# A change to a kernel

A Trainium2 kernel in Tile. Each change is traced through the code before it is run; then its result is given, and at the end why.

## The inputs

From the reference program:

~~~python
D_MODEL = 1024
BATCH = 1
SEQ = 256
DEPTH = 1
D_MIX = D_MODEL
D_A = D_MIX // 2
D_B = D_MIX - D_A
HEAD_CH = 64
N_HEADS_A = D_A // HEAD_CH
N_HEADS_B = D_B // HEAD_CH
CONV_A_WIDTH = 3
CONV_B_WIDTH = 31
D_IN = 3 * D_A + 2 * D_B
N_GROUPS = 4
EXPERTS_PER_GROUP = 8
N_EXPERTS = N_GROUPS * EXPERTS_PER_GROUP
TOP_K_IN_GROUP = 2
D_EXPERT = D_MODEL // 2
EPS = 1e-6
kernel_name = "hybrid_shortconv_conformer_hmoe_encoder"
_drawn_inputs = setup_inputs
def setup_inputs(seed: int = 0) -> dict:
    key = jax.random.key(seed)
    ks = jax.random.split(key, 20)
    f32 = jnp.float32
    nrm = lambda k, shape, scale: jax.random.normal(k, shape, f32) * scale
    L = DEPTH
    return {
        "x": jax.random.normal(ks[0], (BATCH, SEQ, D_MODEL), f32),
        "norm_mix_g": 1.0 + nrm(ks[1], (L, D_MODEL), 0.02),
        "w_in": nrm(ks[2], (L, D_MODEL, D_IN), D_MODEL ** -0.5),
        "conv_a_w": nrm(ks[3], (L, CONV_A_WIDTH, D_A), CONV_A_WIDTH ** -0.5),
        "conv_b_w": nrm(ks[4], (L, CONV_B_WIDTH, D_B), CONV_B_WIDTH ** -0.5),
        "conv_b_bias": nrm(ks[5], (L, D_B), 0.02),
        "ln_b_g": 1.0 + nrm(ks[6], (L, D_B), 0.02),
        "ln_b_b": nrm(ks[7], (L, D_B), 0.02),
        "beta_a": 1.0 + nrm(ks[8], (L, D_A), 0.02),
        "beta_b": 1.0 + nrm(ks[9], (L, D_B), 0.02),
        "w_out": nrm(ks[10], (L, D_MIX, D_MODEL), D_MIX ** -0.5),
        "norm_ffn_g": 1.0 + nrm(ks[11], (L, D_MODEL), 0.02),
        "w_route_group": nrm(ks[12], (L, D_MODEL, N_GROUPS), D_MODEL ** -0.5),
        "b_route_group": nrm(ks[13], (L, N_GROUPS), 0.01),
        "w_route_expert": nrm(ks[14], (L, D_MODEL, N_EXPERTS), D_MODEL ** -0.5),
        "b_route_expert": nrm(ks[15], (L, N_EXPERTS), 0.01),
        "w1": nrm(ks[16], (L, N_EXPERTS, D_MODEL, D_EXPERT), D_MODEL ** -0.5),
        "w3": nrm(ks[17], (L, N_EXPERTS, D_MODEL, D_EXPERT), D_MODEL ** -0.5),
        "w2": nrm(ks[18], (L, N_EXPERTS, D_EXPERT, D_MODEL), D_EXPERT ** -0.5),
        "norm_final_g": 1.0 + nrm(ks[19], (D_MODEL,), 0.02),
    }
def setup_inputs(seed=0):
    import zlib
    import numpy as np
    out = dict(_drawn_inputs(seed))
    spreads = {}
    factors = {'ln_b_g': 3.265,
     'ln_b_b': 3.61,
     'beta_a': 3.465,
     'beta_b': 3.23,
     'norm_ffn_g': 2.863,
     'b_route_group': 8.0,
     'b_route_expert': 4.232,
     'norm_final_g': 2.838}
    for name, (base, spread) in spreads.items():
        noise = np.random.default_rng([zlib.crc32(name.encode()), seed]).standard_normal(out[name].shape)
        drawn = base * np.exp(spread * noise) if base else spread * noise
        out[name] = __import__('jax').numpy.asarray(drawn.astype(out[name].dtype))
    for name, factor in factors.items():
        out[name] = (out[name] * factor).astype(out[name].dtype)
    return out
~~~

## The kernel

This version passes the check below. Parts that the changes do not touch are left out, as marked.

~~~python
from contextlib import ExitStack
import concourse.bass as bass
import concourse.tile as tile
from concourse import mybir
from concourse.bass import ds
from concourse.masks import make_identity
from concourse._compat import with_exitstack
FT = mybir.dt.float32
FR = mybir.dt.float32r
BF = mybir.dt.bfloat16
I32 = mybir.dt.int32
U32 = mybir.dt.uint32
AF = mybir.ActivationFunctionType
OP = mybir.AluOpType
AX = mybir.AxisListType
PSUM = bass.MemoryType.PSUM
P = 128
T = 256
D = 1024
KD = D // P
CM = 512
NB = CM // P
E_ALL = 32
GRP = 4
EPG = E_ALL // GRP
F = 512
KF = F // P
CAP = 64
EPS = 1e-6
NEG = -1e30
BIG = 1024.0
RING = 22
WA, WB = 3, 31
HALO = (WB - 1) // 2
@with_exitstack
def encoder_kernel(ctx, tc, x, norm_mix_g, w_in, conv_a_w, conv_b_w, conv_b_bias, ln_b_g, ln_b_b,
# ... lines 37 to 39 left out
    PE, V, S, G = nc.tensor, nc.vector, nc.scalar, nc.gpsimd
    ring = ctx.enter_context(tc.tile_pool(name="ring", bufs=1))
    cst = ctx.enter_context(tc.tile_pool(name="cst", bufs=1))
    pacc = ctx.enter_context(tc.tile_pool(name="pacc", bufs=1, space=PSUM))
    ps = ctx.enter_context(tc.tile_pool(name="ps", bufs=2, space=PSUM))
    mixctx = ExitStack()
    mx = mixctx.enter_context(tc.tile_pool(name="mx", bufs=1))
    ctx.enter_context(tc.manual_schedule())
    stream = []
    w_in_v = w_in[0].rearrange("(p k) c -> p k c", k=KD)
    COL = {"i": 0, "b": 1, "c": 2, "v": 3, "g": 4}
# ... lines 51 to 54 left out
    for name in "cib":
        c0 = COL[name] * CM
        for h in range(2):
            stream.append((("in", name, h), w_in_v[:, 4 * h:4 * h + 4, c0:c0 + CM]))
    w_out_v = w_out[0].rearrange("(b p) d -> p b d", p=P)
    for j in range(4):
        stream.append((("out", j), w_out_v[:, 2 * j:2 * j + 2, :]))
    w1_v = w1[0].rearrange("e (p k) f -> e p k f", k=KD)
    w3_v = w3[0].rearrange("e (p k) f -> e p k f", k=KD)
    w2_v = w2[0].rearrange("e (p k) d -> e p k d", k=KF)
    NP = E_ALL // 2
    W = {"w1": (w1_v, 4), "w3": (w3_v, 4), "w2": (w2_v, 2)}
    seq = [(pr, nm) for pr in range(NP - 2) for nm in ("w1", "w3", "w2")]
    seq += [(pr, nm) for pr in (NP - 2, NP - 1) for nm in ("w1", "w3")] + [(NP - 2, "w2")]
    for pr, nm in seq:
        wv, n = W[nm]
        for h in range(2):
            for e in (2 * pr, 2 * pr + 1):
                stream.append(((nm, e, h), wv[e][:, n * h:n * (h + 1), :]))
    for c, c0, n in ((0, 0, 512), (1, 512, 256), (2, 768, 256)):
        for e in (E_ALL - 2, E_ALL - 1):
            stream.append((("w2", e, c), w2_v[e][:, :, c0:c0 + n]))
    tiles, owner = {}, {}
    free = [(0, n) for n in range(RING)]
    order, halves = [1000], {}
    nxt = [0]
    def slot(key, dt=FT, name="wt"):
        free.sort()
        owner[key] = free.pop(0)[1]
        return ring.tile([P, 2048], dt, name=name, tag=f"w{owner[key]}")
    def done(*keys, rank=None):
        for key in keys:
            order[0] += 1
            free.append((rank or order[0], owner.pop(key)))
    def both(*keys):
        return [(w, key) for key in keys for w in ("hi", "lo")]
    def fill(upto=None, spare=0):
        while nxt[0] < (len(stream) if upto is None else upto):
            key, src = stream[nxt[0]]
            if key[2:] == (2,):
                tv = halves[key[1]][:, 1]
            elif len(free) <= spare:
                break
            elif src.shape[2] == 256 and key[0] == "w2":
                halves[key[1]] = slot(key).rearrange("p (h a b) -> p h a b", h=2, a=KF)
                tv = halves[key[1]][:, 0]
            else:
                tv = slot(key).rearrange("p (a b) -> p a b", a=src.shape[1])
            nc.sync.dma_start(out=tv, in_=src)
            tiles[key] = tv
            nxt[0] += 1
    NPR = WB + WA + 5
    R_B, R_A, R_BIAS, R_LG, R_LB, R_BA, R_BB = 0, WB, WB + WA, WB + WA + 1, WB + WA + 2, WB + WA + 3, WB + WA + 4
    vb = mx.tile([P, NB, T], FT, name="vb")
# ... lines 109 to 115 left out
    g1 = cst.tile([P, KD], FT, name="g1")
    S.dma_start(out=g1, in_=norm_mix_g.rearrange("o (p k) -> (o p) k", k=KD))
    S.dma_start(out=prow[0:WB], in_=conv_b_w[0])
    S.dma_start(out=prow[R_A:R_A + WA], in_=conv_a_w[0])
    S.dma_start(out=prow[R_BA:R_BA + 1], in_=beta_a)
    S.dma_start(out=prow[R_BB:R_BB + 1], in_=beta_b)
    x1 = cst.tile([P, 2, D], FT, name="x1")
# ... lines 123 to 129 left out
    epst = cst.tile([P, 1], FT, name="epst")
    V.memset(epst, EPS)
    warm = cst.tile([P, 1], FT, name="warm")
    S.activation(warm, epst, AF.Sqrt)
    ident = cst.tile([P, P], FT, name="ident")
    make_identity(nc, ident)
    NR = 8 + E_ALL
    g2 = cst.tile([P, KD], FT, name="g2")
    g2r = mx.tile([KD, P], FT, name="g2r")
    wr = cst.tile([P, KD, NR], FT, name="wr")
    brow = cst.tile([1, NR], FT, name="brow")
    V.memset(wr[:, :, GRP:8], 0.0)
    V.memset(brow[:, GRP:8], NEG)
    fill(10)
    nc.sync.dma_start(out=g2, in_=norm_ffn_g.rearrange("o (p k) -> (o p) k", k=KD))
    gf8 = cst.tile([KD, P], FT, name="gf8")
# ... lines 146 to 148 left out
    nc.sync.dma_start(out=wr[:, :, 8:NR], in_=w_route_expert[0].rearrange("(k p) r -> p k r", k=KD))
    nc.sync.dma_start(out=brow[:, 0:GRP], in_=b_route_group)
    nc.sync.dma_start(out=brow[:, 8:NR], in_=b_route_expert)
    fill(14)
    onesd = cst.tile([P, P], FT, name="onesd")
    V.memset(onesd, 1.0 / CM)
    hsel = cst.tile([P, 2], FT, name="hsel")
    V.memset(hsel, 0.0)
    for a in range(2):
        V.memset(hsel[64 * a:64 * a + 64, a:a + 1], 1.0 / 64.0)
    onerow = cst.tile([1, P], FT, name="onerow")
    V.memset(onerow, 1.0)
    ones_bf = cst.tile([P, P], BF, name="ones_bf")
    V.memset(ones_bf, 1.0)
    tri = cst.tile([P, P], BF, name="tri")
# ... lines 164 to 166 left out
    iota = cst.tile([P, CAP], FT, name="iota")
    G.iota(iota, pattern=[[1, CAP]], base=0, channel_multiplier=0, allow_small_or_imprecise_dtypes=True)
    ioe = cst.tile([P, E_ALL], FT, name="ioe")
    G.iota(ioe, pattern=[[1, E_ALL]], base=0, channel_multiplier=0, allow_small_or_imprecise_dtypes=True)
    gid = cst.tile([P, GRP, EPG], FT, name="gid")
    G.iota(gid, pattern=[[1, GRP], [0, EPG]], base=0, channel_multiplier=0,
           allow_small_or_imprecise_dtypes=True)
    def acc_tiles():
        return [[pacc.tile([P, 512], FT, name=f"acc{a}{b}", tag=f"acc{a}{b}") for b in range(2)]
                for a in range(2)]
    ntmp = [0]
    def tmp():
        ntmp[0] += 1
        return s2[:, ntmp[0] % 8]
    hT = mx.tile([P, KD, T], FT, name="hT")
    ca, y, xT = hT[:, 0:NB], hT[:, NB:], hT
    ss = cst.tile([P, 2], FT, name="ss")
    r1 = cst.tile([P, 2], FT, name="r1")
    pt = [t for row in acc_tiles() for t in row]
    prb = ps.tile([P, T], FT, name="prb", tag="mm")
    for _ in range(14):
# ... lines 188 to 194 left out
    S.activation(r1, ss, AF.Sqrt, bias=epst, scale=1.0 / D)
    V.reciprocal(r1, r1)
    for h in range(2):
        PE.transpose(prb[:, h * P:(h + 1) * P], r1[:, h:h + 1].to_broadcast([P, P]), ident)
    S.copy(rb, prb)
    for k in range(KD):
        V.scalar_tensor_tensor(hT[:, k], pt[k // 2][:, (k % 2) * T:(k % 2) * T + T], g1[:, k:k + 1], rb,
                               op0=OP.mult, op1=OP.mult)
    G.memset(ub[:, :, 0:HALO], 0.0)
    G.memset(ub[:, :, T + HALO:], 0.0)
    for ua in uab:
        G.memset(ua[:, 0:1], 0.0)
        G.memset(ua[:, T + 1:], 0.0)
    xhi = slot("xhi", FR, "xhi").rearrange("p (k t) -> p k t", k=KD)
    xlo = slot("xlo", FR, "xlo").rearrange("p (k t) -> p k t", k=KD)
    hi, lo = {}, {}
    def split_hi(key):
        w = tiles[key]
        h_ = slot(("hi", key), FR, "whi").rearrange("p (a b) -> p a b", a=w.shape[1])
        S.copy(h_, w)
        hi[key] = h_
    def split_lo(key, rank, eng=G):
        w = tiles.pop(key)
        l_ = slot(("lo", key), FR, "wlo").rearrange("p (a b) -> p a b", a=w.shape[1])
        eng.tensor_tensor(l_, w, hi[key].bitcast(FT), op=OP.subtract)
        lo[key] = l_
        done(key, rank=rank)
    NPJ = [0]
    def proj(name, b, between=None):
        NPJ[0] += 1
        p = ps.tile([P, T], FT, name="pj", tag=("h", "mm")[NPJ[0] % 2])
        if name in "gv":
            n = [("in", name, b // 2)] * KD
            sl = [(k, slice(b % 2 * P, (b % 2 + 1) * P)) for k in range(KD)]
        else:
            n = [("in", name, k // 4) for k in range(KD)]
            sl = [(k % 4, slice(b * P, (b + 1) * P)) for k in range(KD)]
        if n[0] not in hi:
            for k in range(KD):
                PE.matmul(p, tiles[n[k]][:, sl[k][0], sl[k][1]], hT[:, k], start=(k == 0), stop=(k == KD - 1))
            return p
        for k in range(KD):
            w = hi[n[k]][:, sl[k][0], sl[k][1]]
            PE.matmul(p, w, xhi[:, k], start=(k == 0), stop=False)
            PE.matmul(p, w, xlo[:, k], start=False, stop=False)
        if between:
            between()
        for k in range(KD):
            PE.matmul(p, lo[n[k]][:, sl[k][0], sl[k][1]], xhi[:, k], start=False, stop=(k == KD - 1))
        return p
    cacc = [pacc.tile([P, 512], FT, name=f"ca{b}", tag=f"acc0{b}") for b in range(2)]
    ready = [False] * NB
    prm = cst.tile([P, NB, NPR], FT, name="prm")
    def conv_one(b):
        a = cacc[b % 2][:, (b // 2) * T:(b // 2) * T + T]
        w = lambda j: prm[:, b, R_B + j:R_B + j + 1]
        V.tensor_scalar(a, ub[:, b, 0:T], w(0), prm[:, b, R_BIAS:R_BIAS + 1], op0=OP.mult, op1=OP.add)
        yield
        for j in range(1, WB):
            V.scalar_tensor_tensor(vb[:, b] if j == WB - 1 else a, ub[:, b, j:j + T], w(j), a,
                                   op0=OP.mult, op1=OP.add)
            yield
# ... lines 257 to 270 left out
    def run_taps(n):
        for _ in range(n):
            if next(taps, False) is False:
                return
    def sig(p):
        sg = tmp()
        S.activation(sg, p, AF.Sigmoid)
        return sg
    def val(b, sg):
        p = proj("v", b)
        V.tensor_tensor(ub[:, b, HALO:HALO + T], p, sg, op=OP.mult)
        ready[b] = True
    G_, V_, C_, I_, B_ = [[("in", n, h) for h in range(2)] for n in "gvcib"]
    pgt = proj("g", 0)
    S.copy(xhi, hT)
    V.tensor_tensor(xlo, hT, xhi.bitcast(FT), op=OP.subtract)
    sg = sig(pgt)
    pp = ps.tile([P, NB, NPR], FT, name="pp", tag="mm")
    for b in range(NB):
        PE.transpose(pp[:, b, :], prow[:, b * P:(b + 1) * P], ident[:NPR, :NPR])
    V.tensor_copy(prm, pp)
    val(0, sg)
    split_hi(G_[1])
    split_lo(G_[1], 23)
    run_taps(13)
    pgt = proj("g", 1)
    split_hi(V_[1])
    sg = sig(pgt)
    split_lo(V_[1], 28)
    val(1, sg)
    done(G_[0], V_[0], rank=24)
    split_hi(C_[0])
    split_lo(C_[0], 32)
    run_taps(13)
    sg = sig(proj("g", 2))
    val(2, sg)
    split_hi(C_[1])
    split_lo(C_[1], 37)
    split_hi(I_[0])
    run_taps(13)
    sg = sig(proj("g", 3))
    val(3, sg)
    S.activation(warm, epst, AF.Sqrt)
    done(*both(G_[1], V_[1]), rank=35)
    split_lo(I_[0], 41)
# ... lines 316 to 319 left out
    fill(spare=3)
    uas = {}
    def a_in(b):
        ai = tmp()
        S.copy(ai, proj("i", b))
        ua = uab[b % 2]
        G.tensor_tensor(ua[:, 1:T + 1], ai, ca[:, b], op=OP.mult)
        uas[b] = ua
    def a_conv(b):
        ua = uas.pop(b)
        for j in range(WA):
            t = y[:, b] if j == 0 else tmp()
            S.mul(t, ua[:, j:j + T], prm[:, b, R_A + j:R_A + j + 1])
            if j:
                G.tensor_tensor(y[:, b], y[:, b], t, op=OP.add)
    def a_out(b, between=None):
        V.tensor_tensor(y[:, b], proj("b", b, between), y[:, b], op=OP.mult)
    hst, sqh = {}, {}
    def head_stat(g0, b, first):
        if first:
            if b == 0:
                hst[g0] = ps.tile([P, NB, 2, 2], FT, name="hs", tag="mm")
            sqh[b] = tmp()
            S.activation(sqh[b], y[:, g0 + b], AF.Square)
            return
        for n in (b, b + 1):
            for h in range(2):
                PE.matmul(hst[g0][:, n, h], sqh[n][:, h * P:(h + 1) * P], hsel, start=True, stop=True)
    def head_factor(g0, b0, n, copy):
        rs = mx.tile([P, NB, 2, 2], FT, name="rs", bufs=2)
        S.activation(rs[:, 0:n], hst[g0][:, b0:b0 + n], AF.Sqrt, bias=epst)
        V.reciprocal(rs[:, 0:n], rs[:, 0:n])
        out_ = []
        for b in range(n):
            rx = tmp().rearrange("p (h a c) -> p h a c", h=2, a=2)
            copy[b](rx, rs[:, b, :, :, None].to_broadcast([P, 2, 2, 64]))
            out_.append(rx)
        return out_
    def head_bcast(*rxs):
        p = ps.tile([P, 2, T], FT, name="hb", tag="h")
        for i, rx in enumerate(rxs):
            for h in range(2):
                PE.transpose(p[:, i, h * P:(h + 1) * P], rx[:, h].rearrange("p a b -> p (a b)"), ident)
        return [p[:, i] for i in range(len(rxs))]
    for b in range(NB):
        S.copy(ca[:, b], proj("c", b))
        if b == 0:
            split_hi(B_[1])
            split_lo(B_[1], 55)
    done(*both(*C_), rank=45)
    fill(spare=2)
    a_in(0)
    split_hi(("out", 2))
# ... lines 373 to 380 left out
    fill(spare=2)
    run_taps(94 - 39)
    ascale = {}
    def a_head(b, n):
        for i, r in enumerate(head_factor(0, b, n, [S.copy] * n)):
            ascale[b + i] = r
    def a_scale(b0):
        for b, p in zip((b0, b0 + 1), head_bcast(ascale[b0], ascale[b0 + 1])):
            t = tmp()
            S.mul(t, p, prm[:, b, R_BA:R_BA + 1])
            G.tensor_tensor(y[:, b], y[:, b], t, op=OP.mult)
    acc1 = [pacc.tile([P, 512], FT, name=f"acc1{b}", tag=f"acc1{b}") for b in range(2)]
    accs = [None, acc1]
    def oproj_a(blk, h, nh):
        w = tiles["out", blk // 2][:, blk % 2, nh * 512:(nh + 1) * 512]
        PE.matmul(accs[h][nh], y[:, blk, h * P:(h + 1) * P], w, start=(blk == 0), stop=False)
# ... lines 397 to 422 left out
    run_taps(200)
    done("s1")
    mu = ps.tile([P, T], FT, name="mu", tag="mm")
    for b in range(NB):
        PE.matmul(mu, onesd, vb[:, b], start=(b == 0), stop=(b == NB - 1))
    fill()
    accs[0] = [pacc.tile([P, 512], FT, name=f"acc0{b}", tag=f"acc0{b}") for b in range(2)]
    rest = [(2, 1, 0), (2, 1, 1), (3, 1, 0), (3, 1, 1)] + [(blk, 0, nh) for blk in range(NB) for nh in range(2)]
    def more(n):
        for _ in range(n):
            if rest:
                oproj_a(*rest.pop(0))
    va = [ps.tile([P, 1], FT, name="va", tag=("mm", "h")[h]) for h in range(2)]
    sqs = ca
    more(1)
    for b in range(NB):
        V.tensor_tensor(vb[:, b], vb[:, b], mu, op=OP.subtract)
        S.activation(sqs[:, b], vb[:, b], AF.Square)
        for h in range(2):
            PE.matmul(va[h], sqs[:, b, h * P:(h + 1) * P], onesd[:, 0:1], start=(b == 0), stop=(b == NB - 1))
    more(1)
    rv = mx.tile([P, 2], FT, name="rv")
    for h in range(2):
        S.activation(rv[:, h:h + 1], va[h], AF.Sqrt, bias=epst)
    S.activation(warm, epst, AF.Silu)
    V.reciprocal(rv, rv)
    prv = ps.tile([P, T], FT, name="prv", tag="mm")
    for h in range(2):
        PE.transpose(prv[:, h * P:(h + 1) * P], rv[:, h:h + 1].to_broadcast([P, P]), ident)
    more(2)
    hst[NB] = ps.tile([P, NB, 2, 2], FT, name="hs", tag="mm")
    for b in range(NB):
        V.tensor_tensor(vb[:, b], vb[:, b], prv, op=OP.mult)
        S.activation(vb[:, b], vb[:, b], AF.Silu, bias=prm[:, b, R_LB:R_LB + 1],
                     scale=prm[:, b, R_LG:R_LG + 1])
    S.activation(warm, epst, AF.Sqrt)
    for b in range(NB):
        sq = tmp()
# ... lines 461 to 475 left out
    fill()
    def oproj(blk, h, c0, n):
        o = accs[h][c0 // 512][:, c0 % 512:c0 % 512 + n]
        ts_ = slice(h * P, (h + 1) * P)
        cs = slice(c0, c0 + n)
        wh = hi["out", 2 + blk // 2][:, blk % 2, cs]
        wl = lo["out", 2 + blk // 2][:, blk % 2, cs]
        PE.matmul(o, yhi[:, blk, ts_], wh, start=False, stop=False)
        PE.matmul(o, yhi[:, blk, ts_], wl, start=False, stop=False)
        PE.matmul(o, ylo[:, blk, ts_], wh, start=False, stop=(blk == NB - 1 and (c0 + n) % 512 == 0))
    lg = cst.tile([P, 2, NR], FT, name="lg")
    gm = cst.tile([P, 2, 8], FT, name="gm")
    gi = cst.tile([P, 2, 8], U32, name="gi")
    gf = cst.tile([P, 2], FT, name="gf")
    le = cst.tile([P, 2, E_ALL], FT, name="le")
    gidf = gid.rearrange("p a b -> p (a b)")
    em = cst.tile([P, 2, 8], FT, name="em")
    ei = cst.tile([P, 2, 8], U32, name="ei")
    ef = cst.tile([P, 2, 2], FT, name="ef")
    m1 = cst.tile([P, 2, E_ALL], FT, name="m1")
    m2 = cst.tile([P, 2, E_ALL], FT, name="m2")
    mb = cst.tile([P, 2, E_ALL], BF, name="mb")
    pm = cst.tile([P, 2, E_ALL], FT, name="pm")
    def route(h):
        V.max(gm[:, h], lg[:, h, 0:8])
        V.max_index(gi[:, h], gm[:, h], lg[:, h, 0:8])
        V.tensor_copy(gf[:, h:h + 1], gi[:, h, 0:1])
        V.tensor_scalar(le[:, h], gidf, gf[:, h:h + 1], NEG, op0=OP.not_equal, op1=OP.mult)
        V.tensor_tensor(le[:, h], le[:, h], lg[:, h, 8:NR], op=OP.add)
        V.max(em[:, h], le[:, h])
        V.max_index(ei[:, h], em[:, h], le[:, h])
        V.tensor_copy(ef[:, h], ei[:, h, 0:2])
        V.tensor_scalar(m1[:, h], ioe, ef[:, h, 0:1], None, op0=OP.is_equal)
        V.scalar_tensor_tensor(mb[:, h], ioe, ef[:, h, 1:2], m1[:, h], op0=OP.is_equal, op1=OP.add)
        V.tensor_scalar(pm[:, h], mb[:, h], -BIG, BIG, op0=OP.mult, op1=OP.add)
    pg = ps.tile([P, KD], FT, name="pg", tag="mm")
    PE.transpose(pg, g2r, ident[:KD, :KD])
    V.tensor_tensor(wr, wr, pg[:, :, None].to_broadcast([P, KD, NR]), op=OP.mult)
    bb = cst.tile([P, NR], FT, name="bb")
    pbb = ps.tile([P, NR], FT, name="pbb", tag="mm")
    PE.matmul(pbb, onerow, brow, start=True, stop=True)
    S.copy(bb, pbb)
    r2 = cst.tile([P, 2], FT, name="r2")
    s4 = cst.tile([P, 2, 4], FT, name="s4")
    def residual(h, q):
        sl = slice(q * 256, (q + 1) * 256)
        V.tensor_tensor(x1[:, h, sl], accs[h][q // 2][:, q % 2 * 256:q % 2 * 256 + 256], x1[:, h, sl], op=OP.add)
        S.activation(vb[:, q], x1[:, h, sl], AF.Square, accum_out=s4[:, h, q:q + 1])
    def turn_x(h, q, copy):
        p = ps.tile([P, 2, P], FT, name="xtp", tag="h")
        for k in range(2):
            PE.transpose(p[:, k], x1[:, h, (2 * q + k) * P:(2 * q + k + 1) * P], ident)
        copy(xT[:, 2 * q:2 * q + 2, h * P:(h + 1) * P], p)
    def logits(h, q):
        hs = slice(h * P, (h + 1) * P)
        if q == 0:
            pls[h] = ps.tile([P, NR], FT, name="pl", tag="mm")
        for k in range(2 * q, 2 * q + 2):
            PE.matmul(pls[h], xT[:, k, hs], wr[:, k], start=(k == 0), stop=(k == KD - 1))
    def scale2(h):
        V.tensor_reduce(out=ss[:, h:h + 1], in_=s4[:, h], axis=AX.X, op=OP.add)
        S.activation(r2[:, h:h + 1], ss[:, h:h + 1], AF.Sqrt, bias=epst, scale=1.0 / D)
        V.reciprocal(r2[:, h:h + 1], r2[:, h:h + 1])
    def finish(h):
        V.scalar_tensor_tensor(lg[:, h], pls[h], r2[:, h:h + 1], bb, op0=OP.mult, op1=OP.add)
    pls = {}
    def onehot_half(g, pr, h, sc):
        for e in range(2):
            n = 2 * pr + e
            V.tensor_scalar(g[:, h, e * CAP:(e + 1) * CAP], iota, pm[:, h, n:n + 1], sc(h, n),
                            op0=OP.is_equal, op1=OP.mult)
    def oproj_b(h, c0, n, between=None):
        for blk in range(NB):
            oproj(blk, h, c0, n)
            if between and blk == 1:
                between()
        for q in range(c0 // 256, (c0 + n) // 256):
            residual(h, q)
    pos = ps.tile([P, 2, E_ALL], FT, name="pos", tag="mm")
    def slot_of(h):
        if h:
            PE.matmul(pos[:, 1], ones_bf, mb[:, 0], start=True, stop=False)
            PE.matmul(pos[:, 1], tri, mb[:, 1], start=False, stop=True)
        else:
            PE.matmul(pos[:, 0], tri, mb[:, 0], start=True, stop=True)
        V.tensor_tensor(pm[:, h], pos[:, h], pm[:, h], op=OP.add)
    pos = ps.tile([P, 2, E_ALL], FT, name="pos", tag="mm")
    def slot_of(h):
        if h:
            PE.matmul(pos[:, 1], ones_bf, mb[:, 0], start=True, stop=False)
            PE.matmul(pos[:, 1], tri, mb[:, 1], start=False, stop=True)
        else:
            PE.matmul(pos[:, 0], tri, mb[:, 0], start=True, stop=True)
        V.tensor_tensor(pm[:, h], pos[:, h], pm[:, h], op=OP.add)
    oproj_b(0, 0, 512)
    oproj_b(0, 512, 512)
    turn_x(0, 0, S.copy)
    turn_x(0, 1, V.tensor_copy)
    scale2(0)
    oproj_b(1, 0, 512)
    turn_x(0, 2, S.copy)
    turn_x(0, 3, S.copy)
    logits(0, 0)
    logits(0, 1)
    def mid():
        logits(0, 2)
        logits(0, 3)
        finish(0)
        route(0)
        turn_x(1, 0, S.copy)
        turn_x(1, 1, S.copy)
    oproj_b(1, 512, 512, mid)
    turn_x(1, 2, S.copy)
    logits(1, 0)
    logits(1, 1)
    slot_of(0)
    turn_x(1, 3, V.tensor_copy)
    logits(1, 2)
    logits(1, 3)
    done(*both(("out", 2), ("out", 3)), "yhl")
    gt0 = slot("gt0")[:, 0:4 * CAP].rearrange("p (h s) -> p h s", h=2)
    fill()
    dummy = ps.tile([P, P], FT, name="dummy", tag="h")
    for _ in range(12):
        PE.transpose(dummy, ident, ident)
    onehot_half(gt0, 0, 0, lambda h, n: r2[:, h:h + 1])
    scale2(1)
    finish(1)
    route(1)
    slot_of(1)
    onehot_half(gt0, 0, 1, lambda h, n: r2[:, h:h + 1])
    mixctx.close()
    wk = ctx.enter_context(tc.tile_pool(name="wk", bufs=1))
    def onehot(pr, sc):
        g = wk.tile([P, 2, 2 * CAP], FT, name="gt", bufs=2)
        for h in range(2):
            onehot_half(g, pr, h, sc)
        return g
    def gather_half(xg, g, q):
        p = ps.tile([P, 4, P], FT, name="gp", tag="mm")
        for k in range(4):
            for h in range(2):
                xk = x1[:, h].rearrange("p (d k) -> p k d", k=KD)
                PE.matmul(p[:, k], xk[:, 4 * q + k], g[:, h], start=(h == 0), stop=(h == 1))
        V.tensor_tensor(xg[:, 4 * q:4 * q + 4], p,
                        g2[:, 4 * q:4 * q + 4, None].to_broadcast([P, 4, P]), op=OP.mult)
    def xg_tile():
        return wk.tile([P, KD, 2 * CAP], FT, name="xg")
    xgs = {0: xg_tile()}
# ... lines 625 to 627 left out
    w12 = cst.tile([P, 2, 2], FT, name="w12")
    pe_ = cst.tile([P, 2, GRP], FT, name="pe_")
    psel = cst.tile([P, 2], FT, name="psel")
    ngm = cst.tile([P, 2], FT, name="ngm")
    nem = cst.tile([P, 2], FT, name="nem")
# ... lines 633 to 637 left out
    wsum = cst.tile([P, 2], FT, name="wsum")
    V.tensor_tensor(wsum, w12[:, :, 0], w12[:, :, 1], op=OP.add)
    V.tensor_tensor(wsum, wsum, psel, op=OP.mult)
    V.reciprocal(wsum, wsum)
    cw = cst.tile([P, 2, E_ALL], FT, name="cw")
    V.tensor_tensor(w12, w12, wsum[:, :, None].to_broadcast([P, 2, 2]), op=OP.mult)
    V.tensor_tensor(m2, mb, m1, op=OP.subtract)
    V.tensor_tensor(m2, m2, w12[:, :, 1:2].to_broadcast([P, 2, E_ALL]), op=OP.mult)
    V.tensor_tensor(m1, m1, w12[:, :, 0:1].to_broadcast([P, 2, E_ALL]), op=OP.mult)
    V.tensor_tensor(cw, m1, m2, op=OP.add)
    cnt = ps.tile([P, E_ALL], FT, name="cnt", tag="mm")
    PE.matmul(cnt, ones_bf, mb[:, 0], start=True, stop=False)
    PE.matmul(cnt, ones_bf, mb[:, 1], start=False, stop=True)
    cmax = cst.tile([P, 1], FT, name="cmax")
    V.tensor_reduce(out=cmax, in_=cnt, axis=AX.X, op=OP.max)
    cint = cst.tile([P, 1], I32, name="cint")
    V.tensor_copy(cint, cmax)
    accm = acc_tiles()
    def spread(g, gw=None):
        p = ps.tile([P, 2, P], FT, name="gwp", tag="mm")
        for h in range(2):
            PE.transpose(p[:, h], g[:, h], ident)
        gw = wk.tile([P, 2, P], FT, name="gw") if gw is None else gw
        S.copy(gw, p)
        return gw
    def hidden(pr):
        xg = xgs.pop(pr)
        hs = []
        for nm in ("w1", "w3"):
            p = ps.tile([P, F], FT, name="ph", tag="h")
            for k in range(KD):
                for e in range(2):
                    w = tiles[nm, 2 * pr + e, k // 4]
                    PE.matmul(p[e * CAP:(e + 1) * CAP], xg[:, k, e * CAP:(e + 1) * CAP], w[:, k % 4],
                              start=(k == 0), stop=(k == KD - 1))
                if k % 4 == 3:
                    done(*[(nm, 2 * pr + e, k // 4) for e in range(2)])
                    fill()
            hs.append(p)
            if nm == "w1":
                sl = wk.tile([P, F], FT, name="sl", bufs=1)
                S.activation(sl, p, AF.Silu)
        V.tensor_tensor(sl, hs[1], sl, op=OP.mult)
        return sl
    def turn(a, at=None):
        p = ps.tile([P, KF, P], FT, name="tp", tag="mm")
        ak = a.rearrange("p (f k) -> p k f", k=KF)
        for k in range(KF):
            PE.transpose(p[:, k], ak[:, k], ident)
        at = wk.tile([P, KF, P], FT, name="at") if at is None else at
        V.tensor_copy(at, p)
        return at
    def down(pr, at):
        pn = [ps.tile([P, 512], FT, name="yp", tag="mm") for _ in range(2)]
        for kh in range(2):
            for nh in range(2):
                for k in (2 * kh, 2 * kh + 1):
                    for e in range(2):
                        w = tiles["w2", 2 * pr + e, kh]
                        PE.matmul(pn[nh][e * CAP:(e + 1) * CAP], at[:, k, e * CAP:(e + 1) * CAP],
                                  w[:, k % 2, nh * 512:(nh + 1) * 512], start=(k == 0), stop=(k == KF - 1))
            done(*[("w2", 2 * pr + e, kh) for e in range(2)])
            fill()
        ys = []
        for nh in range(2):
            ysb = wk.tile([P, 512], FT, name="ysb", bufs=2)
            S.copy(ysb, pn[nh])
            ys.append(ysb)
        return ys
    def combine(pr, gw, ys):
        for h in range(2):
            for nh in range(2):
                PE.matmul(accm[h][nh], gw[:, h], ys[nh], start=(pr == 0), stop=(pr == NP - 2))
    def general():
        top = nc.values_load(cint[0:1, 0:1], min_val=0, max_val=T)
        with tc.If(top > CAP):
            gen = slot("gen")
            cr, cr2 = [gen[:, i * 2 * E_ALL:(i + 1) * 2 * E_ALL].rearrange("p (h e) -> p h e", h=2) for i in range(2)]
            dg2 = gen[:, 1024:1024 + 2 * P].rearrange("p (h t) -> p h t", h=2)
            V.tensor_scalar(cr, pm, float(CAP), None, op0=OP.is_ge)
            V.tensor_tensor(cr, cr, cw, op=OP.mult)
            tT = slot("tT").rearrange("p (k t) -> p k t", k=KD)
            for h in range(2):
                V.tensor_scalar(dg2[:, h], ident, r2[:, h:h + 1], None, op0=OP.mult)
                xk = x1[:, h].rearrange("p (d k) -> p k d", k=KD)
                for k in range(KD):
                    p = ps.tile([P, P], FT, name="ftp", tag="mm")
                    PE.matmul(p, xk[:, k], dg2[:, h], start=True, stop=True)
                    V.tensor_scalar(tT[:, k, h * P:(h + 1) * P], p, g2[:, k:k + 1], None, op0=OP.mult)
            with tc.For_i(0, E_ALL) as e:
                def fetch(wv, k, n):
                    ts = []
                    for h in range(2):
                        tv = slot((k, n, len(owner))).rearrange("p (a b) -> p a b", b=n)
                        nc.sync.dma_start(out=tv, in_=wv[ds(e, 1)][0][:, h * (k // 2):(h + 1) * (k // 2), :])
                        ts.append(tv)
                    return ts
                f1 = fetch(w1_v, KD, F)
                f3 = fetch(w3_v, KD, F)
                f2 = fetch(w2_v, KF, D)
                for h in range(2):
                    hs = []
                    for f in (f1, f3):
                        p = ps.tile([P, F], FT, name="fh", tag="h")
                        for k in range(KD):
                            PE.matmul(p, tT[:, k, h * P:(h + 1) * P], f[k // 4][:, k % 4],
                                      start=(k == 0), stop=(k == KD - 1))
                        hs.append(p)
                    sl = wk.tile([P, F], FT, name="sl", bufs=1)
                    S.activation(sl, hs[0], AF.Silu)
                    a = sl
                    V.scalar_tensor_tensor(a, hs[1], cr[:, h, 0:1], sl, op0=OP.mult, op1=OP.mult)
                    at = turn(a, gen[:, 1536:].rearrange("p (k t) -> p k t", k=KF))
                    for nh in range(2):
                        p = ps.tile([P, 512], FT, name="fy", tag="mm")
                        for k in range(KF):
                            PE.matmul(p, at[:, k], f2[k // 2][:, k % 2, nh * 512:(nh + 1) * 512],
                                      start=(k == 0), stop=(k == KF - 1))
                        sl_ = slice(nh * 512, (nh + 1) * 512)
                        V.tensor_tensor(x1[:, h, sl_], p, x1[:, h, sl_], op=OP.add)
                V.tensor_copy(cr2[:, :, 0:E_ALL - 1], cr[:, :, 1:E_ALL])
                V.tensor_copy(cr[:, :, 0:E_ALL - 1], cr2[:, :, 0:E_ALL - 1])
    prev = None
    for pr in range(NP):
        last = pr == NP - 1
        gn = None if last else onehot(pr + 1, lambda h, n: r2[:, h:h + 1])
        gs = onehot(pr, lambda h, n: cw[:, h, n:n + 1])
        if not last:
            xgs[pr + 1] = xg_tile()
        a = hidden(pr)
        if last:
            break
        if prev is not None:
            combine(*prev)
        else:
            gather_half(xgs[1], gn, 0)
        gw = spread(gs)
        at = turn(a)
        for q in range(0 if prev is not None else 1, 2):
            gather_half(xgs[pr + 1], gn, q)
        if pr < NP - 2:
            prev = (pr, gw, down(pr, at))
    xl = slot("xl")
    gwl = spread(gs, xl[:, 0:2 * P].rearrange("p (h t) -> p h t", h=2))
    atl = turn(a, xl[:, 1024:1024 + KF * P].rearrange("p (k t) -> p k t", k=KF))
    S.activation(warm, epst, AF.Sqrt)
    gfb = slot("gfb")[:, 0:D]
    for nh in range(2):
        p = ps.tile([P, 512], FT, name="gfp", tag="mm")
        for k in range(4):
            PE.matmul(p[:, k * P:(k + 1) * P], ident[0:KD, 4 * nh + k:4 * nh + k + 1].to_broadcast([KD, P]),
                      gf8, start=True, stop=True)
        S.copy(gfb[:, nh * 512:(nh + 1) * 512], p)
    general()
    combine(NP - 2, gw, down(NP - 2, at))
    for h in range(2):
        for nh in range(2):
            sl = slice(nh * 512, (nh + 1) * 512)
            V.tensor_tensor(x1[:, h, sl], accm[h][nh], x1[:, h, sl], op=OP.add)
    s6 = cst.tile([P, 2, 3], FT, name="s6")
    xo = slot("xo").rearrange("p (h d) -> p h d", h=2)
    for c, (c0, n) in enumerate(((0, 512), (512, 256), (768, 256))):
        sl = slice(c0, c0 + n)
        p = ps.tile([P, n], FT, name="yp", tag="mm")
        for k in range(KF):
            for e in range(2):
                PE.matmul(p[e * CAP:(e + 1) * CAP], atl[:, k, e * CAP:(e + 1) * CAP],
                          tiles["w2", 2 * NP - 2 + e, c][:, k], start=(k == 0), stop=(k == KF - 1))
        ysb = wk.tile([P, 512], FT, name="ysb", bufs=2)[:, 0:n]
        S.copy(ysb, p)
        for h in range(2):
            p = pacc.tile([P, n], FT, name="last", tag=f"acc{h}{c % 2}")
            PE.matmul(p, gwl[:, h], ysb, start=True, stop=True)
            V.tensor_tensor(x1[:, h, sl], p, x1[:, h, sl], op=OP.add)
            S.activation(xo[:, 0, sl], x1[:, h, sl], AF.Square, accum_out=s6[:, h, c:c + 1])
            if h:
                V.tensor_tensor(xo[:, h, sl], x1[:, h, sl], gfb[:, sl], op=OP.mult)
    V.tensor_reduce(out=ss, in_=s6, axis=AX.X, op=OP.add)
    S.activation(r2, ss, AF.Sqrt, bias=epst, scale=1.0 / D)
    V.reciprocal(r2, r2)
    ov = out[0].rearrange("(h p) d -> p h d", p=P)
    for nh in range(2):
        sl = slice(nh * 512, (nh + 1) * 512)
        V.scalar_tensor_tensor(x1[:, 0, sl], x1[:, 0, sl], r2[:, 0:1], gfb[:, sl], op0=OP.mult, op1=OP.mult)
        nc.sync.dma_start(out=ov[:, 0, sl], in_=x1[:, 0, sl])
        S.mul(x1[:, 1, sl], xo[:, 1, sl], r2[:, 1:2])
        nc.sync.dma_start(out=ov[:, 1, sl], in_=x1[:, 1, sl])
_INS = ["x", "norm_mix_g", "w_in", "conv_a_w", "conv_b_w", "conv_b_bias", "ln_b_g", "ln_b_b",
        "beta_a", "beta_b", "w_out", "norm_ffn_g", "w_route_group", "b_route_group",
        "w_route_expert", "b_route_expert", "w1", "w3", "w2", "norm_final_g"]
_OUTS = [((1, 256, 1024), "float32")]
def kernel(**inputs):
# ... lines 830 to 835 left out
    for name in _INS:
        a = _np.ascontiguousarray(inputs[name])
        arrays[f"in_{name}_dram"] = a
        args.append(nc.dram_tensor(f"in_{name}_dram", a.shape, mybir.dt.from_np(a.dtype), kind="ExternalInput").ap())
    for i, (shape, dtype) in enumerate(_OUTS):
        dt = mybir.dt.from_np(_np.dtype(dtype))
        args.append(nc.dram_tensor(f"out_{i}_dram", shape, dt, kind="ExternalOutput").ap())
# ... lines 843 to 848 left out
~~~

## The check

Each version is built for the chip and then run in the instruction-level simulator with its race detector on. The run must end, and the outputs must be finite and agree with the reference within bounds. A version can fail by a data race, a semaphore race, a deadlock, NaN or inf, wrong values, a read of memory that it has not written, or a refusal by the build. The simulator fills memory that was never written with NaN and refuses most reads of bytes that still belong to an earlier tile. Tile gives a tile its slot at its first write; tiles of one tag take their slots in the order in which the code first writes them, while other ready work may be reordered; a deadlock over slots is found when the kernel is built.

## Change 1, to the kernel above

~~~diff
--- before.py
+++ after.py
@@ -64,16 +64,17 @@
     w2_v = w2[0].rearrange("e (p k) d -> e p k d", k=KF)
     NP = E_ALL // 2
     W = {"w1": (w1_v, 4), "w3": (w3_v, 4), "w2": (w2_v, 2)}
-    seq = [(pr, nm) for pr in range(NP - 2) for nm in ("w1", "w3", "w2")]
-    seq += [(pr, nm) for pr in (NP - 2, NP - 1) for nm in ("w1", "w3")] + [(NP - 2, "w2")]
+    seq = [(pr, nm) for pr in range(NP - 1) for nm in ("w1", "w3", "w2")]
+    seq += [(NP - 1, "w1"), (NP - 2, "w2"), (NP - 1, "w3")]
+    seq.remove((NP - 2, "w2"))
     for pr, nm in seq:
         wv, n = W[nm]
         for h in range(2):
             for e in (2 * pr, 2 * pr + 1):
                 stream.append(((nm, e, h), wv[e][:, n * h:n * (h + 1), :]))
-    for c, c0, n in ((0, 0, 512), (1, 512, 256), (2, 768, 256)):
+    for c in range(4):
         for e in (E_ALL - 2, E_ALL - 1):
-            stream.append((("w2", e, c), w2_v[e][:, :, c0:c0 + n]))
+            stream.append((("w2", e, c), w2_v[e][:, :, c * 256:(c + 1) * 256]))
     tiles, owner = {}, {}
     free = [(0, n) for n in range(RING)]
     order, halves = [1000], {}
@@ -91,7 +92,7 @@
     def fill(upto=None, spare=0):
         while nxt[0] < (len(stream) if upto is None else upto):
             key, src = stream[nxt[0]]
-            if key[2:] == (2,):
+            if key[0] == "w2" and src.shape[2] == 256 and key[2] % 2:
                 tv = halves[key[1]][:, 1]
             elif len(free) <= spare:
                 break
@@ -149,7 +150,7 @@
     nc.sync.dma_start(out=wr[:, :, 8:NR], in_=w_route_expert[0].rearrange("(k p) r -> p k r", k=KD))
     nc.sync.dma_start(out=brow[:, 0:GRP], in_=b_route_group)
     nc.sync.dma_start(out=brow[:, 8:NR], in_=b_route_expert)
-    fill(14)
+    fill(12)
     onesd = cst.tile([P, P], FT, name="onesd")
     V.memset(onesd, 1.0 / CM)
     hsel = cst.tile([P, 2], FT, name="hsel")
@@ -208,6 +209,16 @@
     xhi = slot("xhi", FR, "xhi").rearrange("p (k t) -> p k t", k=KD)
     xlo = slot("xlo", FR, "xlo").rearrange("p (k t) -> p k t", k=KD)
     hi, lo = {}, {}
+    gvh = slot("gvh", FR, "gvh").rearrange("p (n k c) -> p n k c", n=2, k=KD)
+    gvl = slot("gvl", FR, "gvl").rearrange("p (n k c) -> p n k c", n=2, k=KD)
+    def split_first(n, what):
+        w = tiles["in", "gv"[n], 0][:, :, P:2 * P]
+        if what == "hi":
+            S.copy(gvh[:, n], w)
+            hi["gv"[n]] = gvh[:, n]
+        else:
+            V.tensor_tensor(gvl[:, n], w, gvh[:, n].bitcast(FT), op=OP.subtract)
+            lo["gv"[n]] = gvl[:, n]
     def split_hi(key):
         w = tiles[key]
         h_ = slot(("hi", key), FR, "whi").rearrange("p (a b) -> p a b", a=w.shape[1])
@@ -223,15 +234,19 @@
     def proj(name, b, between=None):
         NPJ[0] += 1
         p = ps.tile([P, T], FT, name="pj", tag=("h", "mm")[NPJ[0] % 2])
-        if name in "gv":
+        if name in "gv" and b < 2:
+            n = [name] * KD
+            sl = [(k, slice(0, P)) for k in range(KD)]
+        elif name in "gv":
             n = [("in", name, b // 2)] * KD
             sl = [(k, slice(b % 2 * P, (b % 2 + 1) * P)) for k in range(KD)]
         else:
             n = [("in", name, k // 4) for k in range(KD)]
             sl = [(k % 4, slice(b * P, (b + 1) * P)) for k in range(KD)]
-        if n[0] not in hi:
+        if b == 0 and name in "gv":
+            w = tiles["in", name, 0]
             for k in range(KD):
-                PE.matmul(p, tiles[n[k]][:, sl[k][0], sl[k][1]], hT[:, k], start=(k == 0), stop=(k == KD - 1))
+                PE.matmul(p, w[:, k, 0:P], hT[:, k], start=(k == 0), stop=(k == KD - 1))
             return p
         for k in range(KD):
             w = hi[n[k]][:, sl[k][0], sl[k][1]]
@@ -282,8 +297,13 @@
         ready[b] = True
     G_, V_, C_, I_, B_ = [[("in", n, h) for h in range(2)] for n in "gvcib"]
     pgt = proj("g", 0)
-    S.copy(xhi, hT)
-    V.tensor_tensor(xlo, hT, xhi.bitcast(FT), op=OP.subtract)
+    split_first(0, "hi")
+    for k in (0, 4):
+        S.copy(xhi[:, k:k + 4], hT[:, k:k + 4])
+        V.tensor_tensor(xlo[:, k:k + 4], hT[:, k:k + 4], xhi[:, k:k + 4].bitcast(FT), op=OP.subtract)
+    split_first(0, "lo")
+    split_first(1, "hi")
+    split_first(1, "lo")
     sg = sig(pgt)
     pp = ps.tile([P, NB, NPR], FT, name="pp", tag="mm")
     for b in range(NB):
@@ -298,7 +318,9 @@
     sg = sig(pgt)
     split_lo(V_[1], 28)
     val(1, sg)
-    done(G_[0], V_[0], rank=24)
+    done(G_[0], V_[0], rank=17)
+    done("gvh", "gvl", rank=22)
+    fill(14)
     split_hi(C_[0])
     split_lo(C_[0], 32)
     run_taps(13)
@@ -361,8 +383,11 @@
             for h in range(2):
                 PE.transpose(p[:, i, h * P:(h + 1) * P], rx[:, h].rearrange("p a b -> p (a b)"), ident)
         return [p[:, i] for i in range(len(rxs))]
-    for b in range(NB):
-        S.copy(ca[:, b], proj("c", b))
+    for b in (0, 2):
+        pc = []
+        pc.append(proj("c", b, lambda: pc.append(None)))
+        S.copy(ca[:, b], pc[-1])
+        S.copy(ca[:, b + 1], proj("c", b + 1))
         if b == 0:
             split_hi(B_[1])
             split_lo(B_[1], 55)
@@ -432,18 +457,20 @@
         for _ in range(n):
             if rest:
                 oproj_a(*rest.pop(0))
-    va = [ps.tile([P, 1], FT, name="va", tag=("mm", "h")[h]) for h in range(2)]
     sqs = ca
     more(1)
     for b in range(NB):
         V.tensor_tensor(vb[:, b], vb[:, b], mu, op=OP.subtract)
         S.activation(sqs[:, b], vb[:, b], AF.Square)
-        for h in range(2):
-            PE.matmul(va[h], sqs[:, b, h * P:(h + 1) * P], onesd[:, 0:1], start=(b == 0), stop=(b == NB - 1))
+    for b in range(1, NB):
+        V.tensor_tensor(sqs[:, 0], sqs[:, 0], sqs[:, b], op=OP.add)
+    more(2)
+    va = ps.tile([P, 2], FT, name="va", tag="mm")
+    for h in range(2):
+        PE.matmul(va[:, h:h + 1], sqs[:, 0, h * P:(h + 1) * P], onesd[:, 0:1], start=True, stop=True)
     more(1)
     rv = mx.tile([P, 2], FT, name="rv")
-    for h in range(2):
-        S.activation(rv[:, h:h + 1], va[h], AF.Sqrt, bias=epst)
+    S.activation(rv, va, AF.Sqrt, bias=epst)
     S.activation(warm, epst, AF.Silu)
     V.reciprocal(rv, rv)
     prv = ps.tile([P, T], FT, name="prv", tag="mm")
@@ -496,7 +523,7 @@
     m2 = cst.tile([P, 2, E_ALL], FT, name="m2")
     mb = cst.tile([P, 2, E_ALL], BF, name="mb")
     pm = cst.tile([P, 2, E_ALL], FT, name="pm")
-    def route(h):
+    def route_a(h):
         V.max(gm[:, h], lg[:, h, 0:8])
         V.max_index(gi[:, h], gm[:, h], lg[:, h, 0:8])
         V.tensor_copy(gf[:, h:h + 1], gi[:, h, 0:1])
@@ -504,6 +531,7 @@
         V.tensor_tensor(le[:, h], le[:, h], lg[:, h, 8:NR], op=OP.add)
         V.max(em[:, h], le[:, h])
         V.max_index(ei[:, h], em[:, h], le[:, h])
+    def route_b(h):
         V.tensor_copy(ef[:, h], ei[:, h, 0:2])
         V.tensor_scalar(m1[:, h], ioe, ef[:, h, 0:1], None, op0=OP.is_equal)
         V.scalar_tensor_tensor(mb[:, h], ioe, ef[:, h, 1:2], m1[:, h], op0=OP.is_equal, op1=OP.add)
@@ -517,10 +545,15 @@
     S.copy(bb, pbb)
     r2 = cst.tile([P, 2], FT, name="r2")
     s4 = cst.tile([P, 2, 4], FT, name="s4")
-    def residual(h, q):
+    def residual(h, q, dve=False):
         sl = slice(q * 256, (q + 1) * 256)
         V.tensor_tensor(x1[:, h, sl], accs[h][q // 2][:, q % 2 * 256:q % 2 * 256 + 256], x1[:, h, sl], op=OP.add)
-        S.activation(vb[:, q], x1[:, h, sl], AF.Square, accum_out=s4[:, h, q:q + 1])
+        if not dve:
+            S.activation(vb[:, q], x1[:, h, sl], AF.Square, accum_out=s4[:, h, q:q + 1])
+    def square(h, q):
+        sl = slice(q * 256, (q + 1) * 256)
+        V.scalar_tensor_tensor(vb[:, q], x1[:, h, sl], 1.0, x1[:, h, sl], op0=OP.mult, op1=OP.mult,
+                               accum_out=s4[:, h, q:q + 1])
     def turn_x(h, q, copy):
         p = ps.tile([P, 2, P], FT, name="xtp", tag="h")
         for k in range(2):
@@ -549,6 +582,7 @@
             oproj(blk, h, c0, n)
             if between and blk == 1:
                 between()
+    def add_b(h, c0, n):
         for q in range(c0 // 256, (c0 + n) // 256):
             residual(h, q)
     pos = ps.tile([P, 2, E_ALL], FT, name="pos", tag="mm")
@@ -568,11 +602,14 @@
             PE.matmul(pos[:, 0], tri, mb[:, 0], start=True, stop=True)
         V.tensor_tensor(pm[:, h], pos[:, h], pm[:, h], op=OP.add)
     oproj_b(0, 0, 512)
+    add_b(0, 0, 512)
     oproj_b(0, 512, 512)
+    add_b(0, 512, 512)
     turn_x(0, 0, S.copy)
     turn_x(0, 1, V.tensor_copy)
     scale2(0)
     oproj_b(1, 0, 512)
+    add_b(1, 0, 512)
     turn_x(0, 2, S.copy)
     turn_x(0, 3, S.copy)
     logits(0, 0)
@@ -581,27 +618,31 @@
         logits(0, 2)
         logits(0, 3)
         finish(0)
-        route(0)
+        route_a(0)
         turn_x(1, 0, S.copy)
         turn_x(1, 1, S.copy)
     oproj_b(1, 512, 512, mid)
+    residual(1, 2, True)
+    residual(1, 3, True)
     turn_x(1, 2, S.copy)
-    logits(1, 0)
-    logits(1, 1)
+    square(1, 2)
+    turn_x(1, 3, V.tensor_copy)
+    S.activation(vb[:, 3], x1[:, 1, 768:], AF.Square, accum_out=s4[:, 1, 3:4])
+    scale2(1)
+    for q in range(4):
+        logits(1, q)
+    route_b(0)
+    finish(1)
+    route_a(1)
     slot_of(0)
-    turn_x(1, 3, V.tensor_copy)
-    logits(1, 2)
-    logits(1, 3)
     done(*both(("out", 2), ("out", 3)), "yhl")
     gt0 = slot("gt0")[:, 0:4 * CAP].rearrange("p (h s) -> p h s", h=2)
     fill()
     dummy = ps.tile([P, P], FT, name="dummy", tag="h")
-    for _ in range(12):
+    for _ in range(16):
         PE.transpose(dummy, ident, ident)
+    route_b(1)
     onehot_half(gt0, 0, 0, lambda h, n: r2[:, h:h + 1])
-    scale2(1)
-    finish(1)
-    route(1)
     slot_of(1)
     onehot_half(gt0, 0, 1, lambda h, n: r2[:, h:h + 1])
     mixctx.close()
@@ -660,10 +701,11 @@
         gw = wk.tile([P, 2, P], FT, name="gw") if gw is None else gw
         S.copy(gw, p)
         return gw
-    def hidden(pr):
-        xg = xgs.pop(pr)
-        hs = []
-        for nm in ("w1", "w3"):
+    acts = {}
+    def hidden(pr, nms=("w1", "w3")):
+        xg = xgs[pr]
+        sl = None
+        for nm in nms:
             p = ps.tile([P, F], FT, name="ph", tag="h")
             for k in range(KD):
                 for e in range(2):
@@ -673,12 +715,12 @@
                 if k % 4 == 3:
                     done(*[(nm, 2 * pr + e, k // 4) for e in range(2)])
                     fill()
-            hs.append(p)
             if nm == "w1":
-                sl = wk.tile([P, F], FT, name="sl", bufs=1)
-                S.activation(sl, p, AF.Silu)
-        V.tensor_tensor(sl, hs[1], sl, op=OP.mult)
-        return sl
+                acts[pr] = wk.tile([P, F], FT, name="sl", bufs=1)
+                S.activation(acts[pr], p, AF.Silu)
+        if "w3" in nms:
+            V.tensor_tensor(acts[pr], p, acts[pr], op=OP.mult)
+        return acts[pr]
     def turn(a, at=None):
         p = ps.tile([P, KF, P], FT, name="tp", tag="mm")
         ak = a.rearrange("p (f k) -> p k f", k=KF)
@@ -764,9 +806,9 @@
         gs = onehot(pr, lambda h, n: cw[:, h, n:n + 1])
         if not last:
             xgs[pr + 1] = xg_tile()
-        a = hidden(pr)
         if last:
             break
+        a = hidden(pr)
         if prev is not None:
             combine(*prev)
         else:
@@ -777,9 +819,8 @@
             gather_half(xgs[pr + 1], gn, q)
         if pr < NP - 2:
             prev = (pr, gw, down(pr, at))
-    xl = slot("xl")
-    gwl = spread(gs, xl[:, 0:2 * P].rearrange("p (h t) -> p h t", h=2))
-    atl = turn(a, xl[:, 1024:1024 + KF * P].rearrange("p (k t) -> p k t", k=KF))
+    hidden(NP - 1, ("w1",))
+    general()
     S.activation(warm, epst, AF.Sqrt)
     gfb = slot("gfb")[:, 0:D]
     for nh in range(2):
@@ -788,30 +829,42 @@
             PE.matmul(p[:, k * P:(k + 1) * P], ident[0:KD, 4 * nh + k:4 * nh + k + 1].to_broadcast([KD, P]),
                       gf8, start=True, stop=True)
         S.copy(gfb[:, nh * 512:(nh + 1) * 512], p)
-    general()
-    combine(NP - 2, gw, down(NP - 2, at))
+    ys = down(NP - 2, at)
+    a = hidden(NP - 1, ("w3",))
+    xl = slot("xl")
+    gwl = spread(gs, xl[:, 0:2 * P].rearrange("p (h t) -> p h t", h=2))
+    combine(NP - 2, gw, ys)
+    atl = turn(a, xl[:, 1024:1024 + KF * P].rearrange("p (k t) -> p k t", k=KF))
     for h in range(2):
         for nh in range(2):
             sl = slice(nh * 512, (nh + 1) * 512)
             V.tensor_tensor(x1[:, h, sl], accm[h][nh], x1[:, h, sl], op=OP.add)
-    s6 = cst.tile([P, 2, 3], FT, name="s6")
+    s6 = cst.tile([P, 2, 4], FT, name="s6")
     xo = slot("xo").rearrange("p (h d) -> p h d", h=2)
-    for c, (c0, n) in enumerate(((0, 512), (512, 256), (768, 256))):
-        sl = slice(c0, c0 + n)
-        p = ps.tile([P, n], FT, name="yp", tag="mm")
+    def down_col(c):
+        p = ps.tile([P, 256], FT, name="yp", tag="mm")
         for k in range(KF):
             for e in range(2):
                 PE.matmul(p[e * CAP:(e + 1) * CAP], atl[:, k, e * CAP:(e + 1) * CAP],
                           tiles["w2", 2 * NP - 2 + e, c][:, k], start=(k == 0), stop=(k == KF - 1))
-        ysb = wk.tile([P, 512], FT, name="ysb", bufs=2)[:, 0:n]
+        ysb = wk.tile([P, 512], FT, name="ysb", bufs=2)[:, 0:256]
         S.copy(ysb, p)
+        return ysb
+    def combine_col(c, ysb):
+        sl = slice(c * 256, (c + 1) * 256)
         for h in range(2):
-            p = pacc.tile([P, n], FT, name="last", tag=f"acc{h}{c % 2}")
+            p = pacc.tile([P, 256], FT, name="last", tag=f"acc{h}{c % 2}")
             PE.matmul(p, gwl[:, h], ysb, start=True, stop=True)
             V.tensor_tensor(x1[:, h, sl], p, x1[:, h, sl], op=OP.add)
             S.activation(xo[:, 0, sl], x1[:, h, sl], AF.Square, accum_out=s6[:, h, c:c + 1])
             if h:
                 V.tensor_tensor(xo[:, h, sl], x1[:, h, sl], gfb[:, sl], op=OP.mult)
+    for c in range(4):
+        ysb = down_col(c)
+        if c:
+            combine_col(c - 1, yprev)
+        yprev = ysb
+    combine_col(3, yprev)
     V.tensor_reduce(out=ss, in_=s6, axis=AX.X, op=OP.add)
     S.activation(r2, ss, AF.Sqrt, bias=epst, scale=1.0 / D)
     V.reciprocal(r2, r2)
~~~

### Trace

1. The diff, in order.
 - Stream: `seq` is reordered, and the last pair's `w2` comes in four 256-column chunks. `fill` packs odd chunks into `halves`, and `fill(14)` becomes `fill(12)`.
 - New ring tiles `gvh` and `gvl`, with `split_first`; `proj` gains a branch for g/v with b < 2; `xhi`/`xlo` are made in two halves; `done` ranks change and `fill(14)` moves.
 - C projections get a `between` and run in pairs.
 - `va` becomes one [P,2] PSUM tile, tag `mm`, fed from summed squares.
 - `route` is split; `square` runs on VectorE; `add_b`, `scale2(1)`, `logits`, `finish(1)` and `slot_of(0)` move.
 - `hidden` takes `nms` and keeps its result in `acts`. The tail runs `w1` of pair 15, `general()`, `down(14)`, `w3` of pair 15, then `spread`, `combine` and `turn`.
 - `s6` has 4 columns; `down_col` and `combine_col` are pipelined.

2. Is every key still streamed once? `range(NP - 1)` gives pairs 0..14. After `remove` the tail is (14,w1),(14,w3),(15,w1),(14,w2),(15,w3), then chunks 0..3. That matches the consumption order w1(15), w2(14), w3(15). It closes.

3. Does chunk packing index correctly? For c=0, `slot(key)` is viewed (h=2, a=4, b=256) = 2048 columns and half 0 is filled. For c=1 the test `key[2] % 2` picks `halves[key[1]][:, 1]`. For c=2 a new slot replaces the entry, and c=3 fills its half. `key[0] == "w2"` is tested first, so a two-part `("out", j)` key never reaches `key[2]`. Ordinary w2 chunks are 1024 wide. It closes.

4. Early ring occupancy: before, 14 streamed plus xhi/xlo = 16. Now 12 plus xhi, xlo, gvh, gvl = 16. After `done(G_[0], V_[0])` and `done("gvh","gvl")`, `fill(14)` adds two, which equals the earlier count. Some holders (`s1`, `s2`) sit in omitted lines, but the total is unchanged.

5. `split_first`: the slice `[:, :, P:2*P]` of [P,8,256] is [P,8,128], and `gvh[:, n]` is the same shape. For b=1, `n = ["g"]*8` and `hi["g"]`, `lo["g"]` are set before `proj("g", 1)`. For b=0 the branch reads `w[:, k, 0:P]` from tiles still present; they are retired only after `val(1, sg)`. `split_hi(V_[1])` uses a different key. It closes.

6. `xhi` halves: k=0 and k=4 cover all 8. For C, `pc` becomes `[None, p]` because `between` runs inside `proj`, so `pc[-1]` is the PSUM tile. b=0,1,2,3 are all copied. Fine.

7. `va`: two single matmuls, each `start=True, stop=True`, go into columns 0 and 1 of one bank. The Trainium skill says `first_mm` clears bits and not data, so column 0 survives. Tag `mm` holds `mu`, whose last reader precedes `va`. The sum over b of `sqs[:, b]` before the 1/512 column gives the same variance. `more` stops safely when `rest` is empty. It closes.

8. Routing: `mid` ends `route_a(0)` with `ei[:, 0]`; `route_b(0)` then writes `mb` and `pm` before `slot_of(0)`. `s4[:,1,0:2]` come from `add_b(1,0,512)`, column 2 from `square(1, 2)` and column 3 from the explicit ACTIVATE, all before `scale2(1)`. `square` has SBUF operands only. `pls[1]` is read by `finish(1)` before `pos` is first written, so at most two `mm` tiles are live. `route_b(1)` precedes `slot_of(1)`. It closes.

9. The tail, ring slots: at `general()` the live stream tiles are w2(14) = 4, w3(15) = 4 and the packed chunks = 4, together 12 of 22. That leaves 10; `general` takes gen, tT and six fetches = 8, and `gfb` one. `down` and `w3` then return eight for `xl` and `xo`. Closed.

10. The tail, `wk` tiles crossing `general()`. `at` (pair 14), `gw`, `gs` and `xgs[15]` are read afterwards; inside `general`, `turn` is handed a view of `gen`, and no `at`, `gw`, `xg` or `gt` is allocated. What of `sl`? `hidden(NP - 1, ("w1",))` runs `acts[pr] = wk.tile([P, F], FT, name="sl", bufs=1)` and `S.activation(acts[pr], p, AF.Silu)`. Pair 14's `sl` was already read by `turn(a)`, so this one obtains the slot.

11. Is pair 15's `sl` finished before `general`'s first write to the same tag? Its remaining accessors are `V.tensor_tensor(acts[pr], p, acts[pr], op=OP.mult)` in `hidden(NP - 1, ("w3",))`, then `turn(a, xl...)`. Both are coded after `general()`. Inside `general`, the first trip (h=0) executes `sl = wk.tile([P, F], FT, name="sl", bufs=1)` and `S.activation(sl, hs[0], AF.Silu)`. Same pool, same tag, one slot.

12. The new tile's first write must wait for the release of `acts[15]`, which depends on all its accessors, including the later multiply and transposes. Those follow the If block, which is scheduled as one unit, and under `manual_schedule` the code order holds. So the ACTIVATE waits on work that comes after the block containing it: a cycle. The body is built whether or not `top > CAP` holds for the data, so small counts do not avoid it. In the earlier kernel `atl = turn(a, xl...)` ran before `general()`, so the slot had been released; the move removed that.

13. The remainder: `ysb` bufs=2 covers `yprev` and the current one. The `last` tags alternate c%2 with their readers in `combine_col`. `s6` gets all four columns. `accm` closes with `stop` at pair 14 before it is read. Nothing else fails.

14. Weighing: early stages, routing and final columns close. The single-slot `sl` held across `general()` cannot be satisfied on any schedule and is found at build, before any value is computed. The forecast is a deadlock over that slot.

Verdict before the run: it deadlocks (chance of passing: 4 in 100).

### Result

The version deadlocked.

~~~text
DeadlockException: Deadlock detected!
Tile sl_3391 (needed by I-3294, BassTileConditionalBlock from kernel.py::755) is waiting for a slot of tag 'sl' (without tag= or offset=, a tile's tag is its name) of pool 'wk' (bufs=1); all of that tag's slots are held by sl_3278.
If the tiles on a line above must be live at the same time, raise bufs= for their tag or give some of them another tag.
  line 896, in kernel: with _tile.TileContext(nc) as tc:
~~~

## Trying a fix

Steps 11 and 12 found this fault: `sl_3391` is the tile inside `general()`'s conditional block I-3294, and `sl_3278` is `acts[15]`, holding tag `sl` of pool `wk` (bufs=1). The block needs storage outside that tag; columns 512:1024 of `gen` are unused.

~~~diff
--- before.py
+++ after.py
@@ -786,5 +786,5 @@
                                       start=(k == 0), stop=(k == KD - 1))
                         hs.append(p)
-                    sl = wk.tile([P, F], FT, name="sl", bufs=1)
+                    sl = gen[:, 512:1024]
                     S.activation(sl, hs[0], AF.Silu)
                     a = sl
~~~

The block no longer asks for tag `sl`, and `acts[15]` may stay live across it. In `gen`, `cr` and `cr2` end at 128, `dg2` covers 1024:1280 and `at` starts at 1536, so 512 columns fit without overlap or new space. The slot order over `general()` otherwise closes by count. The remaining risk is a second fault in the reordered stages that the build stop hid. Chance of passing: 86 in 100.

The patched version passed the check.

The run confirms that, once `general()` takes its activation tile from `gen`, pair 15's `sl` can stay live across the block; the patched version was not run on a chip. The patch cures the fault for the check and gives up no part of the change. The patched line stands inside `tc.If(top > CAP)`, and no printed message shows whether the check's data entered that block, so the values computed there may be untested. The forecast's slot count leans on left-out lines. No run tested the other hunks alone.

## Why change 1 failed

A tile's slot is released only after all its accessors, and a conditional block is scheduled as one unit. Where the code order holds, as under `manual_schedule` here, a tile allocated in the block therefore cannot wait for a slot whose holder is last read behind the block. The change set this up by coding `hidden(NP - 1, ("w3",))` and `atl = turn(a, ...)` after `general()`. Before it, both uses of that tile stood ahead of the block.

On a chip. The build stops while the instructions are being ordered, so no program exists and nothing reaches a chip.

The trace in hindsight. The forecast of a deadlock was right. Steps 10 to 12 decided it.

Step 9 recounted: 4 + 4 + 4 = 12 live ring slots, 10 left, 8 taken in `general()`, then one for `gfb`.

Steps 4 and 9 lean on left-out lines for the holders of ring slots. Step 12's "under `manual_schedule` the code order holds" is an assumption about the builder, consistent with the message.

The patched version passed with only the `sl` line altered, which settles the doubts closed in steps 2 to 9 and 13 as far as this check reaches.

To carry over. When a change splits a producer from its last reader and puts a Tile conditional block between them, list the tags allocated inside that block and check that each keeps enough slots for the block that are not held by tiles read after it. With `bufs=1`, one such tile is enough to deadlock where the code order holds, as under `manual_schedule`; with more slots, the held ones have to be counted.
